# Mixer layer with convolution, gated linear attention and Strassen-form gated feed-forward

A Trainium2 kernel in Tile, and a series of changes to it. Each change is traced through the code, then its result is given.

The kernel takes 512 prompt columns and 8 sample columns (T = 520, two halves of 260) through a convolution and gated linear attention mixer and then a gated feed-forward network. Float32 operands of the large projections are split into F32R parts `hi` and `lo`, and each such product is three TensorE matmuls accumulated in PSUM. The feed-forward uses seven block products per group: 44 up tiles give `z` and `v`, `gate` makes `h` from them, and 5 × 4 down groups add onto the residual `acc`. The main loop does one product per step, finishes the previous one, prepares weights two ahead and resumes each `gate` at the offsets it yields. Dependencies tracked per tile supply the semaphores, while `in_order()` keeps TensorE, VectorE and ScalarE in code order.

## The inputs

The reference program's inputs, by name, type and shape:

~~~text
x_prompt: float32 [1, 512, 2048]
x_sample: float32 [8, 1, 2048]
state_conv: float32 [1, 8, 2, 1024]
state_gla: float32 [1, 8, 4, 128, 256]
state_ffn_conv: float32 [1, 8, 2, 5632]
norm_mix_g: float32 [1, 2048]
w_in: float32 [1, 2048, 6160]
conv_w: float32 [1, 3, 1024]
gate_w2: float32 [1, 16, 512]
gate_b: float32 [1, 512]
gla_norm_g: float32 [1, 1024]
w_out: float32 [1, 2048, 2048]
norm_ffn_g: float32 [1, 2048]
w_up: float32 [1, 2048, 11264]
ffn_conv_w: float32 [1, 3, 5632]
ffn_conv_b: float32 [1, 5632]
w_down: float32 [1, 5632, 2048]
final_norm_g: float32 [2048]
~~~

## The kernel

This version passes the check below. Parts that the changes do not touch are left out, as marked.

~~~python
from collections import deque
from contextlib import ExitStack
import concourse.bass as bass
import concourse.tile as tile
from concourse import mybir
from concourse.masks import make_identity
from concourse._compat import with_exitstack
F32 = mybir.dt.float32
F32R = mybir.dt.float32r
U8 = mybir.dt.uint8
AF = mybir.ActivationFunctionType
ALU = mybir.AluOpType
PSUM = bass.MemoryType.PSUM
DRAM = bass.MemoryType.DRAM
P = 128
D = 2048
KD = D // P
NP = 512
NS = 8
T = NP + NS
HT = T // 2
NH = 4
DV = 256
RANK = 16
FF = 5632
NF = FF // P
CH = 4
NCD = 5
EPS = 1e-6
QSCALE = 128 ** -0.5
TAU = 16.0
# ... lines 32 to 38 left out
):
# ... lines 40 to 43 left out
    cp = ctx.enter_context(tc.tile_pool(name="consts", bufs=1))
    wp = ctx.enter_context(tc.tile_pool(name="weights", bufs=3))
    tp = ctx.enter_context(tc.tile_pool(name="tmp", bufs=8))
    dp = ctx.enter_context(tc.tile_pool(name="scratch", bufs=1, space=DRAM))
    pctx = ctx.enter_context(ExitStack())
    mmp = pctx.enter_context(tc.tile_pool(name="mm", bufs=4, space=PSUM))
    class InOrder:
        engines = (nc.tensor.engine, nc.vector.engine, nc.scalar.engine)
        def __init__(self):
            self.count, self.last = len(self.all()), {}
        def all(self):
            return nc.cur_bb.bb.instructions
        def __call__(self):
            new = self.all()[self.count :]
            self.count += len(new)
            for i in new:
                if i.engine not in self.engines:
                    continue
                if i.engine in self.last:
                    tc.add_manual_dep(
# ... lines 64 to 70 left out
    def tmp():
        return tp.tile([P, T + 2], F32, tag="t", name="t")
    def two(ap):
        return ap.rearrange("p (a b) -> p a b", a=2)
    def load(w, k0, nk, c0, ncol):
        raw = wp.tile([P, 1024], F32, tag="raw", name="raw")[:, : nk * ncol]
        nc.sync.dma_start(
            raw.rearrange("p (k c) -> p k c", k=nk),
            w[k0 * P : (k0 + nk) * P, c0 : c0 + ncol].rearrange("(k p) c -> p k c", p=P),
        )
        return raw, nk
    def parts(raw, nk):
        n = raw.shape[1]
        hi = wp.tile([P, 1024], F32R, tag="hi", name="hi")[:, :n]
        lo = wp.tile([P, 1024], F32R, tag="lo", name="lo")[:, :n]
        nc.scalar.activation(hi, raw, AF.Copy)
        nc.vector.tensor_tensor(lo, raw, hi.bitcast(F32), op=ALU.subtract)
        return (
            hi.rearrange("p (k c) -> p k c", k=nk),
            lo.rearrange("p (k c) -> p k c", k=nk),
        )
    def piece(*where):
        return parts(*load(*where))
    def split(src, hi, lo, scale=None):
        if scale is None:
            nc.scalar.activation(hi, src, AF.Copy)
            nc.vector.tensor_tensor(lo, src, hi.bitcast(F32), op=ALU.subtract)
        else:
            nc.scalar.activation(hi, src, AF.Copy, scale=scale)
            nc.vector.scalar_tensor_tensor(
                lo, src, scale, hi.bitcast(F32), op0=ALU.mult, op1=ALU.subtract
            )
    def halves(t):
        return t[:, :HT], t[:, HT:T]
    def mm3(outs, lhs, acts, first, last):
        wh, wl = lhs
        xh, xl = acts
        for i, (w, x) in enumerate(((wh, xh), (wh, xl), (wl, xh))):
            for o, xx in zip(outs, x):
                nc.tensor.matmul(o, w, xx, start=first and i == 0, stop=last and i == 2)
    soon, queue = deque(), deque()
    def tick():
        if soon:
            soon.popleft()()
            return
        while queue:
            try:
                next(queue[0])
                return
            except StopIteration:
                queue.popleft()
    def drain():
        while soon or queue:
            tick()
    def new_mm():
        return [mmp.tile([P, 512], F32, tag="mm", name="mm") for _ in range(2)]
    def span(ps, w, acts, k0, pk0, nk, nkt):
        outs = [x[:, :HT] for x in ps]
        for k in range(k0, k0 + nk):
            mm3(outs, (w[0][:, k - pk0, :], w[1][:, k - pk0, :]), acts[k], k == 0, k == nkt - 1)
    def group(w, c0, acts):
        ps = new_mm()
        ws = [piece(w, k0, 8, c0, P) for k0 in (0, 8)]
        for k0 in range(0, KD, 4):
            span(ps, ws[k0 // 8], acts, k0, k0 // 8 * 8, 4, KD)
            tick()
        return ps
    idn = cp.tile([P, P], F32, name="idn")
    make_identity(nc, idn)
    ones = cp.tile([P, P], F32, name="ones")
    nc.vector.memset(ones, 1.0)
    eps_t = cp.tile([P, 1], F32, name="eps_t")
    nc.vector.memset(eps_t, EPS)
    actx = ctx.enter_context(ExitStack())
    bigA = actx.enter_context(tc.tile_pool(name="bigA", bufs=1, side="right"))
    bctx = ctx.enter_context(ExitStack())
    b12p = bctx.enter_context(tc.tile_pool(name="b12", bufs=1))
    QW = NP // 2 + NS
    def quarter(pool, tag, w=HT):
        return pool.tile([P, QW], F32R, tag=tag, name=tag)[:, :w]
    xa = []
    for k in range(KD):
        if k < KD // 2:
            xa.append([(quarter(bigA, f"x{s}{k}"), quarter(b12p, f"x{s}{k}b")) for s in "hl"])
        else:
            xa.append(
                [halves(bigA.tile([P, T], F32R, tag=f"x{s}{k}", name=f"x{s}{k}")) for s in "hl"]
            )
    xT_d = dp.tile([KD, P, T], F32, name="xT_d")
    x1_d = dp.tile([KD, P, T], F32, name="x1_d")
    o_d = dp.tile([NH * 2, P, T], F32, name="o_d")
    t_d = dp.tile([KD, P, T], F32, name="t_d")
    v_d = dp.tile([NH, NS, DV], F32, name="v_d")
    par = cp.tile([P, 68], F32, name="par")
    parf = cp.tile([P, 176], F32, name="parf")
    stc = cp.tile([P, 8, 16], F32, name="stc")
    stf = cp.tile([P, NF, 16], F32, name="stf")
    R = cp.tile([P, T], F32, name="R")
    glr = cp.tile([P, T], F32, tag="glr", name="glr")[:32, :]
# ... lines 170 to 172 left out
    fcw, fcb = parf[:, 0 : 3 * NF], parf[:, 3 * NF : 4 * NF]
    def ptt(out, a, b, op):
        nc.gpsimd.tensor_tensor(out, a, b, op=op)
    def newton(r, v, t, eng):
        eng.tensor_tensor(t, r, r, op=ALU.mult)
        eng.tensor_tensor(t, t, v, op=ALU.mult)
        eng.tensor_scalar(t, t, -0.5, 1.5, op0=ALU.mult, op1=ALU.add)
        eng.tensor_tensor(r, r, t, op=ALU.mult)
    def rsqrt(src, n, v, r, t, eng):
        nc.scalar.activation(v, src, AF.Identity, scale=1.0 / n, bias=eps_t)
        nc.scalar.activation(r, v, AF.Ln)
        nc.scalar.activation(r, r, AF.Exp, scale=-0.5)
        newton(r, v, t, eng)
    LEVELS = [64, 32, 16, 8, 4, 2, 1]
    masks = {}
    idn8 = cp.tile([P, P], U8, name="idn8")
    def make_masks(mkp):
        nc.vector.tensor_copy(idn8, idn)
        for s in LEVELS:
            mf = mkp.tile([P, P], F32, tag="mf", name="mf", bufs=2)
# ... lines 193 to 204 left out
            masks[s] = cp.tile([P, P], U8, name=f"mask{s}")
            nc.vector.tensor_copy(masks[s], mf)
    with ExitStack() as es:
        sp = es.enter_context(tc.tile_pool(name="start", bufs=1))
        tpp = es.enter_context(tc.tile_pool(name="startps", bufs=2, space=PSUM))
        def tps():
            return tpp.tile([P, 1024], F32, tag="tp", name="tp")
        wg = sp.tile([P, KD, P], F32R, name="wg")
        nc.gpsimd.memset(wg.bitcast(F32), 0.0)
        def low_rank_weights():
            raw = sp.tile([P, KD, RANK], F32, name="wgraw")
            nc.sync.dma_start(raw, w_in[:, 6144:6160].rearrange("(k p) c -> p k c", p=P))
            nc.scalar.activation(wg[:, :, 0:16], raw, AF.Copy)
            nc.vector.tensor_tensor(
                wg[:, :, 16:32], raw, wg[:, :, 0:16].bitcast(F32), op=ALU.subtract
            )
        def low_rank_gate(ps, k0, nk):
            for k in range(k0, k0 + nk):
                for j in range(2):
                    for b in range(2):
                        nc.tensor.matmul(
                            ps[b][:, :HT], wg[:, k, :], xa[k][j][b],
                            start=k == 0 and j == 0, stop=k == KD - 1 and j == 1,
                        )
        prow = sp.tile([68, P], F32, name="prow")
        xs = sp.tile([NS, D], F32, name="xs")
        xc = [[sp.tile([P, 4, P], F32, name=f"x0{j}") for j in range(4)]]
        xc += [sp.tile([P, 4, 512], F32, name=f"xc{c}") for c in range(1, 4)]
        def load_x(dst, f0):
            n = dst.shape[2]
            nc.sync.dma_start(dst, x_prompt[:, f0 : f0 + n].rearrange("(t p) f -> p t f", p=P))
        def x_part(k, t):
            c, j = k // 4, k % 4
            return xc[0][j][:, t, :] if c == 0 else xc[c][:, t, j * P : (j + 1) * P]
# ... lines 239 to 256 left out
        part = sp.tile([P, 4, 7], F32, name="part")
        parts_s = sp.tile([NS, 4], F32, name="parts_s")
        var = sp.tile([P, 5], F32, name="var")
        nc.vector.memset(var, float(D))
        gm = sp.tile([P, 16], F32, name="gm")
# ... lines 262 to 264 left out
        def x_tile(k):
            ps = tps()
            for t in range(4):
                nc.tensor.transpose(ps[:, t * P : (t + 1) * P], x_part(k, t), idn)
            nc.tensor.transpose(ps[:, NP:T], xs[:, k * P : (k + 1) * P], idn[:NS, :NS])
            for b in range(2):
                split(ps[:, b * HT : (b + 1) * HT], xa[k][0][b], xa[k][1][b], gm[:, k : k + 1])
            st = tmp()
            nc.vector.tensor_copy(st[:, :T], ps[:, :T])
            nc.sync.dma_start(xT_d[k], st[:, :T])
        srow = sp.tile([P, P], F32, name="srow")
        frow = sp.tile([64, 11 * P], F32, name="frow")
        prow2 = sp.tile([P, P], F32, name="prow2")
        prow3 = sp.tile([P, P], F32, name="prow3")
# ... lines 279 to 295 left out
        def param_columns():
            ps = tps()
            nc.tensor.transpose(ps[:, :68], prow, idn[:68, :68])
            nc.tensor.transpose(ps[:, 128:256], srow, idn)
            nc.tensor.transpose(ps[:, 512:600], prow2[:88, :], idn[:88, :88])
            nc.tensor.transpose(ps[:, 600:688], prow3[:88, :], idn[:88, :88])
            nc.vector.tensor_copy(par, ps[:, :68])
            nc.vector.tensor_copy(stc.rearrange("p a b -> p (a b)"), ps[:, 128:256])
            nc.vector.tensor_copy(parf, ps[:, 512:688])
        def state_columns():
            ps = tps()
            for j in range(11):
                nc.tensor.transpose(
                    ps[:, j * 64 : (j + 1) * 64], frow[:, j * P : (j + 1) * P], idn[:64, :64]
                )
            for g in range(4):
                nc.vector.tensor_copy(
                    stf[:, g * 11 : (g + 1) * 11, :],
                    ps[:, : 11 * 64].rearrange("p (j g r) -> p j g r", j=11, g=4)[:, :, g, :],
                )
# ... lines 316 to 350 left out
        rs, tn, vv = (sp.tile([P, 5], F32, name=f"rs{i}") for i in range(3))
# ... lines 352 to 357 left out
        for t in range(4):
            nc.tensor.matmul(
                ps[:, t * P : (t + 1) * P], rs[:, t : t + 1].to_broadcast([P, P]), idn,
                start=True, stop=True,
            )
        nc.tensor.matmul(
            ps[:, NP:T], rs[:NS, 4:5].to_broadcast([NS, P]), idn[:NS, :NS],
            start=True, stop=True,
        )
        nc.vector.tensor_copy(R, ps[:, :T])
        low_rank_gate(glr_ps, 12, 4)
        for o, ps, r in zip(halves(glr), glr_ps, halves(R)):
            nc.vector.tensor_tensor(o, ps[:32, :HT], r[:32, :], op=ALU.mult)
        make_masks(sp)
    msp = pctx.enter_context(tc.tile_pool(name="misc", bufs=4, space=PSUM))
    def bank():
        return msp.tile([P, 512], F32, tag="ms", name="ms")
    def evac(ps, out, r=R):
        for o, p, rr in zip(halves(out), ps, halves(r)):
            nc.vector.tensor_tensor(o, p[:, :HT], rr, op=ALU.mult)
    def conv_tap(c, z, w, taps, j, bias=None):
        tap = w[:, 2 * taps + j : 2 * taps + j + 1]
        if bias is None:
            nc.vector.tensor_scalar(c[:, :T], z[:, 2:], tap, None, op0=ALU.mult)
        else:
            nc.scalar.activation(c[:, :T], z[:, 2:], AF.Identity, scale=tap, bias=bias)
    def conv_rest(c, z, w, taps, j, st):
        tap = lambda i: w[:, i * taps + j : i * taps + j + 1]
        for i in (1, 0):
            nc.vector.scalar_tensor_tensor(
                c[:, :NP], z[:, i : i + NP], tap(i), c[:, :NP], op0=ALU.mult, op1=ALU.add
            )
            nc.vector.scalar_tensor_tensor(
                c[:, NP:T], st[:, i::2], tap(i), c[:, NP:T], op0=ALU.mult, op1=ALU.add
            )
    def conv(z, w, taps, j, st):
        c = tmp()
        conv_tap(c, z, w, taps, j)
        conv_rest(c, z, w, taps, j, st)
        return c
    def rsqrt_sums(src):
        pss = []
        for b in range(2):
            pss.append(bank())
            nc.tensor.matmul(
                pss[b][:, :HT], ones, src[:, b * HT : (b + 1) * HT], start=True, stop=True
            )
        return pss
    def rsqrt_rest(pss, n, out):
        v, t = tmp()[:, :T], tmp()[:, :T]
        for ps, vv in zip(pss, halves(v)):
            nc.scalar.activation(vv, ps[:, :HT], AF.Identity, scale=1.0 / n, bias=eps_t)
        nc.scalar.activation(out, v, AF.Ln)
        yield
        nc.scalar.activation(out, out, AF.Exp, scale=-0.5)
        newton(out, v, t, nc.gpsimd)
        yield
    def rsqrt_wide(src, n, out):
        for _ in rsqrt_rest(rsqrt_sums(src), n, out):
            pass
    zp = actx.enter_context(tc.tile_pool(name="zpads", bufs=1, side="right"))
    yt1 = actx.enter_context(tc.tile_pool(name="yt1", bufs=1, side="right"))
    zpad = [zp.tile([P, T + 2], F32, name=f"zpad{i}") for i in range(2)]
    for z in zpad:
        nc.vector.memset(z[:, 0:2], 0.0)
    zcount = [0]
    last = [None]
    def next_z():
        zcount[0] += 1
        return zpad[zcount[0] % 2]
    def keep_last(z, j, n, new_p, new_s, get=bank):
        jj = j % n
        if jj == 0:
            last[0] = zp.tile([P, 10, n], F32, tag=f"last{n}", name="last", bufs=2)
        nc.gpsimd.tensor_copy(last[0][:, :, jj], z[:, NP:])
        if jj == n - 1:
            lt, c0 = last[0], (j - n + 1) * P
            def out():
                ps = get()
                nc.tensor.transpose(
                    ps[: 10 * n, :P], lt.rearrange("p r j -> p (r j)"), idn
                )
                flat = zp.tile([110, P], F32, tag="flat", name="flat", bufs=2)
                nc.scalar.activation(flat[: 10 * n, :], ps[: 10 * n, :P], AF.Copy)
                for r in range(10):
                    dst = new_p[0, 0, r] if r < 2 else new_s[0, r - 2, 1]
                    nc.sync.dma_start(
                        dst[c0 : c0 + n * P].rearrange("(j p) -> j p", p=P),
                        flat[r * n : (r + 1) * n, :],
                    )
            soon.append(lambda: None)
            soon.append(out)
    with ExitStack() as mix:
        slots = [None] * KD
        def slot(k):
            return [slots[k].tile([P, T], F32R, tag=f"y{s}{k}", name=f"y{s}{k}") for s in "hl"]
        slots[:4] = [yt1] * 4
        ym = [slot(k) for k in range(4)]
        def conv_tile(j):
            ps = group(w_in, 1024 + j * P, xa)
            cgr = tmp()
            evac(ps, cgr[:, :T])
            ps = group(w_in, 2048 + j * P, xa)
            hr = tmp()
            evac(ps, hr[:, :T])
            z = next_z()
            ptt(z[:, 2:], cgr[:, :T], hr[:, :T], ALU.mult)
            keep_last(z, j, 8, new_conv_p, new_conv_s)
            c = conv(z, cw, 8, j, stc[:, j, :])
            ps = group(w_in, j * P, xa)
            bgr, ya = tmp(), tmp()
            evac(ps, bgr[:, :T])
            nc.vector.tensor_tensor(ya[:, :T], bgr[:, :T], c[:, :T], op=ALU.mult)
            split(ya[:, :T], ym[j][0], ym[j][1])
        with ExitStack() as gl:
            gp = gl.enter_context(tc.tile_pool(name="gla", bufs=1))
            at = gp.tile([P, 4, P], F32, name="at")
            nc.gpsimd.memset(at, 0.0)
            qm = gp.tile([P, NS, 32], F32, name="qm")
            nc.gpsimd.memset(qm, 0.0)
            sel = gp.tile([P, NS], F32, name="sel")
            nc.gpsimd.memset(sel, 0.0)
            for j in range(4):
                nc.gpsimd.affine_select(
                    out=sel, in_=sel, compare_op=ALU.not_equal, fill=1.0,
                    base=-32 * j, pattern=[[-1, NS]], channel_multiplier=1,
                )
            w2s = gp.tile([32, 512], F32, name="w2s")
            for i in range(2):
                nc.sync.dma_start(w2s[16 * i : 16 * (i + 1), :], gate_w2[0])
            done = [0]
            def v_rows(v, vt, d, c0, n):
                pb = bank()
                for c in range(c0, c0 + n):
                    nc.tensor.transpose(
                        pb[:, (c - c0) * P : (c - c0 + 1) * P], v[:, c * P : (c + 1) * P], idn
                    )
                nc.scalar.activation(
                    vt[:, c0 : c0 + n, d * P : (d + 1) * P],
                    pb[:, : n * P].rearrange("p (c k) -> p c k", c=n), AF.Copy,
                )
            def v_samples(v, h):
                ps = bank()
                for d in range(2):
                    nc.tensor.transpose(ps[:NS, d * P : (d + 1) * P], v[d][:, NP:T], idn)
                vss = gp.tile([NS, DV], F32, tag="vss", name="vss")
                nc.scalar.activation(vss, ps[:NS, :DV], AF.Copy)
                nc.sync.dma_start(v_d[h], vss)
            def gla_head(h, q, k, vt):
# ... lines 507 to 522 left out
                bc = gp.tile([P, 4, P], F32, tag="bc", name="bc")
# ... lines 524 to 528 left out
                asm = gp.tile([P, NS], F32, tag="asm", name="asm", bufs=2)
# ... lines 530 to 536 left out
                def level(s):
# ... lines 538 to 541 left out
                    e = gp.tile([P, NP], F32, tag="e", name="e", bufs=2)
                    L = gp.tile([P, NP], F32, tag="L", name="L", bufs=2)
# ... lines 544 to 554 left out
                def scores(lhs, rhs, mask):
                    pb = bank()
                    for c in range(4):
                        nc.tensor.matmul(
                            pb[:, c * P : (c + 1) * P], lhs[:, c, :], rhs[:, c, :],
                            start=True, stop=True,
                        )
                    nc.vector.copy_predicated(
                        at, mask[:, None, :].to_broadcast([P, 4, P]),
                        pb.rearrange("p (c i) -> p c i", c=4),
                    )
                def sample_pair(b0):
                    s0 = gp.tile([P, 2, DV], F32, tag="s0", name="s0", bufs=2)
# ... lines 568 to 570 left out
                    vb = gp.tile([P, 2, DV], F32, tag="vb", name="vb", bufs=2)
# ... lines 572 to 585 left out
                def sample_out(b0, s0):
                    for i in range(2):
                        b = b0 + i
                        j = b % 4
                        nc.tensor.matmul(
                            pos[32 * j : 32 * (j + 1), :DV], qm[:, b, :], s0[:, i, :],
                            start=b < 4, stop=b >= 4, tile_position=(0, 32 * j),
                        )
# ... lines 594 to 618 left out
                for i, s in enumerate(LEVELS):
                    L = Ls[i].rearrange("p (c i) -> p c i", c=4)
# ... lines 621 to 627 left out
                    if i == len(LEVELS) - 3:
                        qb = gp.tile([P, 4, P], F32, tag="qb", name="qb")
                        nc.scalar.activation(qb, bc, AF.Exp, scale=1.0 / TAU)
                        ec = gp.tile([P, 4], F32, tag="ec", name="ec")
                        nc.gpsimd.tensor_copy(ec, qb[:, :, P - 1])
                        kc = gp.tile([P, 4, P], F32, tag="e", name="kc", bufs=2)
# ... lines 634 to 639 left out
                    if i == 6:
                        os_ = gp.tile([P, DV], F32, tag="os", name="os")
                        nc.scalar.activation(os_, pos[:, :DV], AF.Copy)
                    yield
                o = gp.tile([P, 2, T], F32, tag="o", name="o")
# ... lines 645 to 647 left out
                kt = gp.tile([P, 4, P], F32, tag="L", name="kt", bufs=2)
# ... lines 649 to 659 left out
                S = gp.tile([P, DV], F32, tag="S", name="S")
# ... lines 661 to 702 left out
            for h in range(NH):
                ps = group(w_in, 3584 + h * P, xa) if h else first[0]
                k = gp.tile([P, T], F32, tag="qk", name="k", bufs=5)
# ... lines 706 to 708 left out
                q = gp.tile([P, T], F32, tag="qk", name="q", bufs=5)
# ... lines 710 to 713 left out
                vt = gp.tile([P, 4, DV], F32, tag="vt", name="vt", bufs=2)
                v = []
                for d in range(2):
                    ps = group(w_in, 4096 + h * DV + d * P, xa)
                    t = gp.tile([P, T], F32, tag="v", name="v", bufs=2)
# ... lines 719 to 728 left out
        slots[4:] = [yctx.enter_context(tc.tile_pool(name="yt2", bufs=1, side="right"))] * 12
# ... lines 730 to 744 left out
        ssq = cp.tile([P, T], F32, tag="glr", name="ssq")
        xq = {}
        half = {}
        def quarter_sums(k, t21, t34):
            (b11, b12), (b21, b22) = half[k], half[k + 8]
            (t2, t1), (t3, t4) = halves(t21), halves(t34)
            nc.vector.tensor_tensor(t1, b11, b12, op=ALU.subtract)
            nc.vector.scalar_tensor_tensor(t2, t1, -1.0, b22, op0=ALU.mult, op1=ALU.subtract)
            nc.vector.tensor_tensor(t3, b22, b12, op=ALU.subtract)
            nc.vector.scalar_tensor_tensor(t4, t2, -1.0, b21, op0=ALU.mult, op1=ALU.subtract)
        def projected(m, ps, xt):
# ... lines 756 to 764 left out
            else:
                q = [bigA.tile([P, T], F32R, tag=f"x{s}{m}", name=f"x{s}{m}") for s in "hl"]
# ... lines 767 to 769 left out
        def kept(m, xt):
            nc.gpsimd.dma_start(x1_d[m], xt[:, :T])
            if m == 0:
                nc.scalar.activation(ssq, xt[:, :T], AF.Square)
            else:
                sq = tmp()
                nc.scalar.activation(sq[:, :T], xt[:, :T], AF.Square)
                ptt(ssq, ssq, sq[:, :T], ALU.add)
        def sums_parts(k, src):
            q = slot(k)
            split(src, *q)
            for j, x in enumerate(zip(*(halves(y) for y in q))):
                xq[(4, 5, 6, 7)[2 * (k // 8) + j], k % 8] = list(x)
        def load_sums(k):
            t = tmp()[:, :T]
            nc.sync.dma_start(t, t_d[k])
            sums_parts(k, t)
        LK = KD // 2 - 1
# ... lines 788 to 805 left out
        for k0 in range(0, KD, 4):
            raw = wp.tile([P, 1024], F32, tag="raw", name="raw")
# ... lines 808 to 830 left out
    wxp = wx.enter_context(tc.tile_pool(name="sums", bufs=2))
    for dst, src in ((new_conv_s, state_conv), (new_ffn_s, state_ffn_conv)):
        nc.gpsimd.dma_start(dst[0, :, 0, :], src[0, :, 1, :])
    ORDER = (1, 5, 6, 2, 7, 3, 4)
    INPUT = {1: 1, 2: 2, 3: 3, 4: 7, 5: 5, 6: 4, 7: 6}
    PLACE = {6: 0, 5: 1, 7: 2, 4: 3, 2: 4, 3: 5, 1: 6}
    NG = KD // 4
    def up_source(t, m, k):
        c0 = (m - 1) * FF + t * P
        return w_up[(k - 1) * 1024 : k * 1024, c0 : c0 + P].rearrange("(k p) c -> p k c", p=P)
    def down_source(c, g, m, k):
        c0 = (4 * g + 2 * (m - 1)) * P
        return w_down[8 * c * P : 8 * (c + 1) * P, c0 : c0 + 2 * P].rearrange(
            "(i t p) c -> t p i c", t=2, p=P
        )[k - 1]
    def weights(source, *where):
        raw, s = {}, wxp.tile([P, 1024], F32, tag="s", name="s", bufs=1)
        for m, k in ((1, 1), (2, 1), (2, 2), (1, 2)):
            w = (wp if m == 1 else wxp).tile(
# ... lines 850 to 854 left out
        def plus(out, x, y):
            return lambda: nc.vector.tensor_tensor(out, x, y, op=ALU.add)
        src = {
            1: raw[1, 1], 2: raw[1, 2], 3: s, 4: raw[2, 2], 5: s, 6: s, 7: raw[2, 1],
        }
# ... lines 860 to 862 left out
        }
        return dict(src=src, sums=sums, bank={}, used=set())
    order = [("up", (t,), r) for t in range(NF) for r in (ORDER if t else (1, 2, 5, 6, 4, 7, 3))]
    NU = len(order)
    order += [("down", (c, g), r) for c in range(NCD) for g in range(NG) for r in ORDER]
    groups = list(dict.fromkeys((kind, at) for kind, at, _ in order))
    state, his, los = {}, {}, {}
    def begin(n):
        kind, at = groups[n]
        state[at] = weights(up_source if kind == "up" else down_source, *at)
    def prepare(i):
        def sum_next():
            if i + 1 < len(order):
                _, at, r = order[i + 1]
                if r in state[at]["sums"]:
                    state[at]["sums"][r]()
        if i >= len(order):
            return
        in_place = i + 1 < len(order) and order[i + 1][2] == 6
        _, at, r = order[i]
        src = state[at]["src"][r]
        his[i] = wp.tile([P, 1024], F32R, tag="hi", name="hi")
        nc.scalar.activation(his[i], src, AF.Copy)
        if not in_place:
            sum_next()
        los[i] = wp.tile([P, 1024], F32R, tag="lo", name="lo")
        nc.vector.tensor_tensor(los[i], src, his[i].bitcast(F32), op=ALU.subtract)
        if in_place:
            sum_next()
    def minus(out, ps, x):
        nc.vector.scalar_tensor_tensor(out, ps, -1.0, x, op0=ALU.mult, op1=ALU.subtract)
    def add(out, x, y):
        nc.vector.tensor_tensor(out, x, y, op=ALU.add)
    BANK = {1: "a", 6: "a", 7: "a", 4: "a", 5: "c", 2: "e", 3: "f"}
    BANK0 = {1: "a", 2: "e", 5: "c", 3: "c", 6: "b", 7: "b", 4: "d"}
    def mm_bank():
        return mmp.tile([P, 512], F32, tag="mm", name="mm")
    def up_product(i):
        _, (t,), r = order[i]
        st = state[t,]
        b = (BANK if t else BANK0)[r]
        if b not in st["bank"]:
            st["bank"][b] = (mm_bank if t or b in "bcd" else bank)()[:, :HT]
        wh, wl = (x.rearrange("p (k c) -> p k c", k=8) for x in (his.pop(i), los.pop(i)))
        for k in range(8):
            xh, xl = xq[INPUT[r], k]
            for j, (w, x) in enumerate(((wh, xh), (wh, xl), (wl, xh))):
                nc.tensor.matmul(
                    st["bank"][b], w[:, k, :], x, start=b not in st["used"] and k == 0 and j == 0,
                    stop=k == 7 and j == 2, skip_group_check=True,
                )
        st["used"].add(b)
    def copied(st, b):
        st["bank"][b] = bank()[:, :HT]
        st["used"].add(b)
        nc.scalar.activation(st["bank"][b], st["bank"]["a"], AF.Copy)
    def up_finish(i):
        _, (t,), r = order[i]
        st = state[t,]
        bk = st["bank"]
        if r == 1:
            st["z"] = next_z()
        z1, z2 = st["z"][:, 2 : 2 + HT], st["z"][:, 2 + HT : 2 + T]
        if r == 7:
            st["v"] = tmp()
            v1, v2 = halves(st["v"][:, :T])
        if not t:
            if r == 1:
                st["c"] = tmp()[:, :HT]
                nc.scalar.activation(st["c"], bk["a"], AF.Copy)
            elif r == 2:
                add(z1, bk["e"], st["c"])
            elif r == 6:
                st["u"] = halves(tmp()[:, :T])
                add(st["u"][0], bk["b"], st["c"])
            elif r == 7:
                u3 = st["u"][1]
                add(u3, bk["b"], st["c"])
                minus(v2, bk["c"], u3)
                minus(v1, bk["d"], u3)
            elif r == 3:
                add(z2, bk["c"], st["u"][0])
        elif r == 1:
            copied(st, "e")
        elif r == 6:
            copied(st, "f")
        elif r == 5:
            st["c"] = tmp()[:, :HT]
            nc.scalar.activation(st["c"], bk["c"], AF.Copy)
        elif r == 2:
            nc.vector.tensor_tensor(z1, bk["e"], R[:, :HT], op=ALU.mult)
        elif r == 7:
            minus(v2, bk["a"], st["c"])
        elif r == 3:
            add(z2, bk["f"], st["c"])
            nc.vector.tensor_tensor(z2, z2, R[:, HT:], op=ALU.mult)
            keep_last(st["z"], t, 11, new_ffn_p, new_ffn_s, mm_bank)
        elif r == 4:
            nc.scalar.activation(st["v"][:, :HT], bk["a"], AF.Copy, scale=-1.0)
    def stored(src, dst):
        n = src.shape[1]
        hi = wxp.tile([P, T], F32R, tag="fh", name="fh")[:, :n]
        lo = src.bitcast(F32R)
        split(src, hi, lo)
        for d, x in zip(dst, (hi, lo)):
            if len(d.shape) == 3:
                x = two(x)
                d = d.rearrange("f p c -> p f c")
            nc.gpsimd.dma_start(d, x)
    def gate(t):
        st = state.pop((t,))
        z, v = st["z"], st["v"]
        if not t:
            nc.vector.tensor_tensor(z[:, 2 : 2 + T], z[:, 2 : 2 + T], R, op=ALU.mult)
            keep_last(z, t, 11, new_ffn_p, new_ffn_s, mm_bank)
        c = tmp()
        conv_tap(c, z, fcw, NF, t, fcb[:, t : t + 1])
        conv_rest(c, z, fcw, NF, t, stf[:, t, :])
        yield 1
        s = tmp()
        nc.scalar.activation(s[:, :T], c[:, :T], AF.Silu)
        ptt(s[:, :T], s[:, :T], R, ALU.mult)
        yield 3
        h = tmp()[:, :T]
        nc.vector.tensor_tensor(h, v[:, :T], s[:, :T], op=ALU.mult)
        yield 4
        if t >= NF - CH:
            stored(h, hl_d[t - NF + CH])
            return
        if t % 2 == 0:
            even[t] = h
            return
        he, dst = even.pop(t - 1), f_d[t // 8]
        i = t // 2 % 4
        t21, t34 = tmp()[:, :T], tmp()[:, :T]
        (b11, b12), (b21, b22), (t2, t1), (t3, t4) = map(halves, (he, h, t21, t34))
        nc.vector.tensor_tensor(t1, b11, b12, op=ALU.subtract)
        minus(t2, t1, b22)
        nc.vector.tensor_tensor(t3, b22, b12, op=ALU.subtract)
        minus(t4, t2, b21)
        yield 8
        stored(b11, [dst[6, x, i] for x in range(2)])
        yield 10
        stored(t21, [dst[0:2, x, i] for x in range(2)])
        yield 11
        stored(t34, [dst[2:4, x, i] for x in range(2)])
        stored(h, [dst[4:6, x, i] for x in range(2)])
    f_d = [dp.tile([7, 2, 4, P, HT], F32R, name=f"f_d{c}") for c in range(NCD)]
    hl_d = [[dp.tile([P, T], F32R, name=f"h{s}_d{t}") for s in "hl"] for t in range(CH)]
    even = {}
    def two_banks(name):
        return dnp[0].tile([P, 1024], F32, tag=name, name=name)
    def inner(ps):
        return ps.rearrange("p (m c) -> p m c", m=2)[:, :, :HT]
    def load_form(c, j):
        home = (7 * c + j) % 8
        parts_ = []
        for x in range(2):
            tiles = []
            for q in range(2):
                t = slots[2 * home + q].tile(
                    [P, T], F32R, tag=f"y{'hl'[x]}{2 * home + q}", name="form"
                )
                nc.gpsimd.dma_start(
                    two(t), f_d[c][PLACE[ORDER[j]], x, 2 * q : 2 * q + 2].rearrange("i p c -> p i c")
                )
                tiles += halves(t)
            parts_.append(tiles)
        xd[c, ORDER[j]] = list(zip(*parts_))
    def load_residual(g):
        for q in range(4):
            m, b = 4 * g + 2 * (q // 2), q % 2
            n = 4 * g + q
            acc[g, q] = bigA.tile([P, T], F32, tag=f"x{'hl'[n % 2]}{8 + n // 2}", name="acc")
            nc.gpsimd.dma_start(
                two(acc[g, q]),
                x1_d[m : m + 2, :, b * HT : (b + 1) * HT].rearrange("m p c -> p m c"),
            )
    def load_last():
        for i in range(CH):
            for b, (t0, n) in enumerate(PARTS):
                q = []
                for x in range(2):
                    t = quarter(bigA, f"x{'hl'[x]}{2 * i + b}", QW)[:, :n]
                    nc.gpsimd.dma_start(t, hl_d[i][x][:, t0 : t0 + n])
                    q.append([t])
                hs[b].append(q)
    PARTS = [(256, 264), (0, 256)]
    hs = [[], []]
    xd, acc, h5, dnp = {}, {}, {}, []
    def down_product(i):
        _, (c, g), r = order[i]
        st = state[c, g]
        b = BANK[r]
        if b not in st["bank"]:
            st["bank"][b] = two_banks("xy"[(g + (b == "c")) % 2])
        ps = inner(st["bank"][b])
        wh, wl = (x.rearrange("p (k c) -> p k c", k=4) for x in (his.pop(i), los.pop(i)))
        for k in range(4):
            xh, xl = xd[c, r][k]
            for m in range(2):
                for j, (w, x) in enumerate(((wh, xh), (wh, xl), (wl, xh))):
                    nc.tensor.matmul(
                        ps[:, m, :], w[:, k, m * P : (m + 1) * P], x,
                        start=b not in st["used"] and k == 0 and j == 0,
                        stop=k == 3 and j == 2, skip_group_check=True,
                    )
        st["used"].add(b)
    def down_finish(i):
        _, (c, g), r = order[i]
        st = state[c, g]
        bk = st["bank"]
        def onto(q, b, op=ALU.add):
            a = two(acc[g, q])
            nc.vector.tensor_tensor(a, a, inner(bk[b]), op=op)
        if r in (1, 6):
            b = "e" if r == 1 else "f"
            bk[b] = seeded.pop(b) if b in seeded else two_banks(b)
            st["used"].add(b)
            nc.scalar.activation(inner(bk[b]), inner(bk["a"]), AF.Copy)
        elif r == 5:
            if c == 0:
                pool, tag, w = ((cp, "glr", T), (cp, "R", T), (zp, "zpad0", T + 2),
                                (zp, "zpad1", T + 2))[g]
                h5[g] = pool.tile([P, w], F32, tag=tag, name="h5")[:, :T]
                nc.scalar.activation(two(h5[g]), inner(bk["c"]), AF.Copy)
            else:
                nc.vector.tensor_tensor(two(h5[g]), two(h5[g]), inner(bk["c"]), op=ALU.add)
            if c == NCD - 1:
                ptt(acc[g, 1], acc[g, 1], h5[g], ALU.add)
                ptt(acc[g, 3], acc[g, 3], h5[g], ALU.subtract)
        elif r == 2:
            onto(0, "e")
# ... lines 1096 to 1104 left out
    prepare(1)
    steps, seeded = [], {}
    for i, (kind, at, r) in enumerate(order):
        j, n = i % 7, i // 7
        if j == 0 and n + 1 < len(groups):
            begin(n + 1)
        if i:
            (up_finish if i <= NU else down_finish)(i - 1)
        if i == NU:
            pctx.close()
            dnp.append(pctx.enter_context(tc.tile_pool(name="down", bufs=1, space=PSUM)))
            seeded = {b: two_banks(b) for b in "ef"}
        (up_product if kind == "up" else down_product)(i)
        if i == NU:
            x = xd[0, 1][0][0]
            for ps in seeded.values():
                for m in range(2):
                    nc.tensor.matmul(inner(ps)[:, m, :], x[:, :P], x, start=True, stop=True)
        prepare(i + 2)
        if 1 <= n <= NF and j == 0:
            steps.append([gate(n - 1), i, 0])
        for s in list(steps):
            while s and s[1] + s[2] <= i:
                s[2] = next(s[0], None)
                if s[2] is None:
                    steps.remove(s)
                    s = None
        tick()
        if i == 2:
            factors = rsqrt_rest(rsqrt_sums(ssq), D, R)
        if i in (3, 4):
            next(factors)
        if kind == "up" and n == NF - 1:
            if j == 4:
                for x in range(4):
# ... lines 1140 to 1142 left out
        if kind == "down":
            c, g = at
            if c == 0 and j == 0:
                if g == 0:
                    load_residual(0)
                    for x in (4, 5, 6):
                        load_form(0, x)
            if c == 0 and j == 3 and g + 1 < NG:
                load_residual(g + 1)
            if c + 1 < NCD:
                if g == 1 and j == 1:
                    load_form(c + 1, 0)
                if g == NG - 1 and j >= 1:
                    load_form(c + 1, j)
            elif g == 0 and j == 1:
                load_last()
        in_order()
    down_finish(len(order) - 1)
    in_order()
    assert not steps and not even
    pctx.close()
    mmp = pctx.enter_context(tc.tile_pool(name="mm", bufs=4, space=PSUM))
    msp = pctx.enter_context(tc.tile_pool(name="misc", bufs=4, space=PSUM))
    yctx.close()
    fp = ctx.enter_context(tc.tile_pool(name="fin", bufs=1, side="right"))
    gf = fp.tile([P, D], F32, name="gf")
    nc.gpsimd.dma_start(gf, final_norm_g.partition_broadcast(P))
    def half(b, tiles):
        t0, n = PARTS[b]
        fin = fp.tile([P, len(tiles), D], F32, name="y")
        sums = fp.tile([P, 3, 4], F32, tag="sums", name="sums", bufs=2)
        nc.vector.memset(sums, 1.0)
        pt, outs = [None], {}
        def rows(m):
            if m % 4 == 0:
                pt[0] = [bank() for _ in tiles]
            out = outs.pop(m)
            for i, (u0, un) in enumerate(tiles):
                nc.tensor.transpose(
                    pt[0][i][:un, (m % 4) * P : (m % 4 + 1) * P],
                    out[:, u0 - t0 : u0 - t0 + un], idn,
                )
            if m % 4 == 3:
                b = m // 4
                for i, (u0, un) in enumerate(tiles):
                    junk = tmp()
                    nc.scalar.activation(
                        junk[:un, :512], pt[0][i][:un, :], AF.Square,
# ... lines 1191 to 1196 left out
        for m2 in range(0, KD, 2):
            wh, wl = piece(w_down, NF - CH, CH, m2 * P, 2 * P)
            for m in (m2, m2 + 1):
                ps = mm_bank()
# ... lines 1201 to 1216 left out
        def finish():
            rows(KD - 1)
            var, vv, rs, tn = (
                fp.tile([P, 3], F32, tag=f"fin{i}", name="fin", bufs=2) for i in range(4)
# ... lines 1221 to 1236 left out
_INS = [
# ... lines 1238 to 1241 left out
_OUTS = [
# ... lines 1243 to 1245 left out
def kernel(**inputs):
# ... lines 1247 to 1253 left out
    for name in _INS:
        a = _np.ascontiguousarray(inputs[name])
        arrays[f"in_{name}_dram"] = a
        args.append(
            nc.dram_tensor(
# ... lines 1259 to 1261 left out
    for i, shape in enumerate(_OUTS):
        args.append(
            nc.dram_tensor(f"out_{i}_dram", shape, _mybir.dt.float32, kind="ExternalOutput").ap()
# ... lines 1265 to 1270 left out
~~~

## The check

Each version is built for the chip and then run in the instruction-level simulator with its race detector on. The run must end, and the outputs must be finite and agree with the reference within bounds. A version can fail by a data race (a PSUM bank conflict among them), a semaphore race, a deadlock, NaN or inf, wrong values, a read of memory that it has not written, or a refusal by the build. The simulator fills memory that was never written with NaN and refuses most reads of bytes that still belong to an earlier tile. Tile gives a tile its slot at its first write; tiles of one tag take their slots in the order in which the code first writes them, while other ready work may be reordered; a deadlock over slots is found when the kernel is built.

## Change 1, to the kernel above

~~~diff
--- before.py
+++ after.py
@@ -425,15 +425,18 @@
     def next_z():
         zcount[0] += 1
         return zpad[zcount[0] % 2]
-    def keep_last(z, j, n, new_p, new_s, get=bank):
+    def keep_last(z, j, n, new_p, new_s, get=None):
         jj = j % n
         if jj == 0:
             last[0] = zp.tile([P, 10, n], F32, tag=f"last{n}", name="last", bufs=2)
-        nc.gpsimd.tensor_copy(last[0][:, :, jj], z[:, NP:])
+        if get:
+            nc.scalar.activation(last[0][:, :, jj], z[:, NP:], AF.Copy)
+        else:
+            nc.gpsimd.tensor_copy(last[0][:, :, jj], z[:, NP:])
         if jj == n - 1:
             lt, c0 = last[0], (j - n + 1) * P
             def out():
-                ps = get()
+                ps = (get or bank)()
                 nc.tensor.transpose(
                     ps[: 10 * n, :P], lt.rearrange("p r j -> p (r j)"), idn
                 )
@@ -938,8 +941,8 @@
             elif r == 7:
                 u3 = st["u"][1]
                 add(u3, bk["b"], st["c"])
-                minus(v2, bk["c"], u3)
-                minus(v1, bk["d"], u3)
+                add(v2, bk["c"], u3)
+                add(v1, bk["d"], u3)
             elif r == 3:
                 add(z2, bk["c"], st["u"][0])
         elif r == 1:
@@ -952,19 +955,18 @@
         elif r == 2:
             nc.vector.tensor_tensor(z1, bk["e"], R[:, :HT], op=ALU.mult)
         elif r == 7:
-            minus(v2, bk["a"], st["c"])
+            add(v2, bk["a"], st["c"])
         elif r == 3:
             add(z2, bk["f"], st["c"])
             nc.vector.tensor_tensor(z2, z2, R[:, HT:], op=ALU.mult)
             keep_last(st["z"], t, 11, new_ffn_p, new_ffn_s, mm_bank)
         elif r == 4:
-            nc.scalar.activation(st["v"][:, :HT], bk["a"], AF.Copy, scale=-1.0)
+            nc.scalar.activation(st["v"][:, :HT], bk["a"], AF.Copy)
     def stored(src, dst):
         n = src.shape[1]
         hi = wxp.tile([P, T], F32R, tag="fh", name="fh")[:, :n]
-        lo = src.bitcast(F32R)
-        split(src, hi, lo)
-        for d, x in zip(dst, (hi, lo)):
+        split(src, hi, src.bitcast(F32R))
+        for d, x in zip(dst, (hi.bitcast(F32), src)):
             if len(d.shape) == 3:
                 x = two(x)
                 d = d.rearrange("f p c -> p f c")
@@ -981,10 +983,11 @@
         yield 1
         s = tmp()
         nc.scalar.activation(s[:, :T], c[:, :T], AF.Silu)
-        ptt(s[:, :T], s[:, :T], R, ALU.mult)
+        yield 2
+        nc.vector.tensor_tensor(v[:, :T], v[:, :T], R, op=ALU.mult)
         yield 3
         h = tmp()[:, :T]
-        nc.vector.tensor_tensor(h, v[:, :T], s[:, :T], op=ALU.mult)
+        nc.vector.scalar_tensor_tensor(h, v[:, :T], -1.0, s[:, :T], op0=ALU.mult, op1=ALU.mult)
         yield 4
         if t >= NF - CH:
             stored(h, hl_d[t - NF + CH])
@@ -1006,9 +1009,10 @@
         stored(t21, [dst[0:2, x, i] for x in range(2)])
         yield 11
         stored(t34, [dst[2:4, x, i] for x in range(2)])
+        yield 15
         stored(h, [dst[4:6, x, i] for x in range(2)])
-    f_d = [dp.tile([7, 2, 4, P, HT], F32R, name=f"f_d{c}") for c in range(NCD)]
-    hl_d = [[dp.tile([P, T], F32R, name=f"h{s}_d{t}") for s in "hl"] for t in range(CH)]
+    f_d = [dp.tile([7, 2, 4, P, HT], F32, name=f"f_d{c}") for c in range(NCD)]
+    hl_d = [[dp.tile([P, T], F32, name=f"h{s}_d{t}") for s in "hl"] for t in range(CH)]
     even = {}
     def two_banks(name):
         return dnp[0].tile([P, 1024], F32, tag=name, name=name)
@@ -1023,8 +1027,9 @@
                 t = slots[2 * home + q].tile(
                     [P, T], F32R, tag=f"y{'hl'[x]}{2 * home + q}", name="form"
                 )
-                nc.gpsimd.dma_start(
-                    two(t), f_d[c][PLACE[ORDER[j]], x, 2 * q : 2 * q + 2].rearrange("i p c -> p i c")
+                nc.sync.dma_start(
+                    two(t.bitcast(F32)),
+                    f_d[c][PLACE[ORDER[j]], x, 2 * q : 2 * q + 2].rearrange("i p c -> p i c"),
                 )
                 tiles += halves(t)
             parts_.append(tiles)
@@ -1034,7 +1039,7 @@
             m, b = 4 * g + 2 * (q // 2), q % 2
             n = 4 * g + q
             acc[g, q] = bigA.tile([P, T], F32, tag=f"x{'hl'[n % 2]}{8 + n // 2}", name="acc")
-            nc.gpsimd.dma_start(
+            nc.sync.dma_start(
                 two(acc[g, q]),
                 x1_d[m : m + 2, :, b * HT : (b + 1) * HT].rearrange("m p c -> p m c"),
             )
@@ -1044,7 +1049,7 @@
                 q = []
                 for x in range(2):
                     t = quarter(bigA, f"x{'hl'[x]}{2 * i + b}", QW)[:, :n]
-                    nc.gpsimd.dma_start(t, hl_d[i][x][:, t0 : t0 + n])
+                    nc.gpsimd.dma_start(t.bitcast(F32), hl_d[i][x][:, t0 : t0 + n])
                     q.append([t])
                 hs[b].append(q)
     PARTS = [(256, 264), (0, 256)]
~~~

The change drops the negations when `v` is written, applies -1.0 and `R` to `v` in `gate`, copies FFN `last` rows on ScalarE, keeps `f_d` and `hl_d` as F32, moves loads to `nc.sync`, and delays `stored(h)`. Two things are to be checked: whether every writer of `v` agrees with `gate` on sign and scale, and whether `h` can hold its `tmp` slot until that store.

`v` has four writers: for tile 0 `add(v2, bk["c"], u3)` and `add(v1, bk["d"], u3)`, for later tiles `add(v2, bk["a"], st["c"])` and the plain copy at `r == 4`. Each is the exact negative of the write it replaces. `gate` starts at step G = 7(t + 1), after the last of them, multiplies `v` by `R` once at G+2, and forms `h` with factor -1.0 and an `s` that no longer carries `R`. The product is the old `h`: one sign, one `R`, both halves alike.

`tmp` has 8 slots. For odd t up to 39, `h` is written at G+3 and now last read at G+15. At G+8 `he`, `h`, `t21`, `t34` and the next tile's `v`, `c`, `s` are live, seven tiles. At G+10 they are `h`, `t21`, `t34`, the next tile's `v`, `s`, `h` and one `st["c"]`, again seven. `t21` and `t34` end by G+11, so the longer hold meets at most five live tiles.

The last such store falls at step 295, before the down phase at 308. F32 views on both sides copy without a cast, so `nc.sync` may load them.

Verdict: it passes the check.

Result: the version passed the check.

## Change 2, to the kernel above

~~~diff
--- before.py
+++ after.py
@@ -952,7 +952,7 @@
         elif r == 2:
             nc.vector.tensor_tensor(z1, bk["e"], R[:, :HT], op=ALU.mult)
         elif r == 7:
-            minus(v2, bk["a"], st["c"])
+            add(v2, bk["a"], st["c"])
         elif r == 3:
             add(z2, bk["f"], st["c"])
             nc.vector.tensor_tensor(z2, z2, R[:, HT:], op=ALU.mult)
~~~

For tiles after the first, `up_finish` at `r == 7` now writes `v2` as the sum of `bk["a"]` and `st["c"]`, where it wrote the negated sum. Two things are to be checked: whether `v2` has the sign that `gate` expects when it multiplies `v` by `s`, and whether both halves of `st["v"]` follow one sign convention, the `r == 4` write included.

In the kernel above, `gate` forms `h` as `v` times `s`, and `s` is the Silu value times `R`, with no sign of its own. It is therefore written for a `v2` equal to -(`bk["a"]` + `st["c"]`), which is what `minus` produced. With `add`, `v2` is the positive sum for tiles 1 to 43, and `gate` is unchanged, so columns 260 to 519 of `h` come out negated.

The other half is still written at `r == 4` with `scale=-1.0`, so it keeps the old convention. One `st["v"]` now holds a negated first half and an unnegated second half. Tile 0 takes its own branch and still uses `minus` for both.

`h` goes on through the block differences, `f_d` and `hl_d`, all linear in it. For 43 of 44 tiles the feed-forward term of prompt columns 260 to 511 and of the eight sample columns enters the residual with reversed sign. `z` never reads `v`, so the saved convolution rows stay right while both main outputs are wrong.

Verdict: it gives wrong values.

Result: the version gave wrong values.

~~~text
output 0 (1, 512, 2048): relative error 1.186e+00 (under 2e-2 is asked for); farthest at (0, 338, 1664): -10.585729598999023 for 12.044214248657227
output 1 (8, 1, 2048): relative error 1.395e+00 (under 2e-2 is asked for); farthest at (3, 0, 578): 6.949045658111572 for -9.725566864013672
output 2 (1, 1, 2, 1024): relative error 6.173e-07 (under 2e-2 is asked for); farthest at (0, 0, 0, 218): -4.870114803314209 for -4.870110511779785
output 3 (1, 1, 4, 128, 256): relative error 2.532e-06 (under 2e-2 is asked for); farthest at (0, 0, 2, 15, 116): 10.78022575378418 for 10.780295372009277
output 4 (1, 1, 2, 5632): relative error 2.733e-06 (under 2e-2 is asked for); farthest at (0, 0, 0, 786): 3.6209559440612793 for 3.6209897994995117
[cut]
~~~

## Change 3, to the kernel above

~~~diff
--- before.py
+++ after.py
@@ -1113,13 +1113,14 @@
         if i == NU:
             pctx.close()
             dnp.append(pctx.enter_context(tc.tile_pool(name="down", bufs=1, space=PSUM)))
-            seeded = {b: two_banks(b) for b in "ef"}
+            for b in "ef":
+                seeded[b] = two_banks(b)
+                for m in range(2):
+                    x = xd[0, 1][0][0]
+                    nc.tensor.matmul(
+                        inner(seeded[b])[:, m, :], x[:, :P], x, start=True, stop=True
+                    )
         (up_product if kind == "up" else down_product)(i)
-        if i == NU:
-            x = xd[0, 1][0][0]
-            for ps in seeded.values():
-                for m in range(2):
-                    nc.tensor.matmul(inner(ps)[:, m, :], x[:, :P], x, start=True, stop=True)
         prepare(i + 2)
         if 1 <= n <= NF and j == 0:
             steps.append([gate(n - 1), i, 0])
~~~

The two seeding matmuls of each `seeded` bank pair now follow its `two_banks` call directly and precede the first `down_product`, where they followed it. Two things are to be checked: whether `xd[0, 1][0][0]` is loaded and PSUM of the closed pools is free when the seeds run, and whether the seeds leave the `e` and `f` banks so that copied values are later accumulated onto.

In step `i == NU` the first product is `r` = 1 of group (0, 0), and `down_product` reads `xd[0, 1][0]` itself in that step. The entry the seeds use is thus present at this point, and their read waits for its load as the product's does. `pctx.close()` and the opening of `down` still come first. That pool has tags x, y, e and f with `bufs=1`, two banks each, which is all 8 banks. The product writes x, so seeds in e and f contend with it for no slot.

Each seed writes 260 columns of one bank with `start=True`. The Trainium skill, page "PSUM — Partial Sum Buffer", states that such a matmul clears written-bits only in its own bank, sets them on the columns it writes, and that ScalarE writes leave them alone. The first product's start clears bank bits in x alone. The copies into e and f come at steps NU+1 and NU+3, and `st["used"]` makes products 2 and 3 run without start, so they add onto the copied values.

Verdict: it passes the check.

Result: the version passed the check.

## Change 4, to the kernel above

~~~diff
--- before.py
+++ after.py
@@ -958,7 +958,7 @@
             nc.vector.tensor_tensor(z2, z2, R[:, HT:], op=ALU.mult)
             keep_last(st["z"], t, 11, new_ffn_p, new_ffn_s, mm_bank)
         elif r == 4:
-            nc.scalar.activation(st["v"][:, :HT], bk["a"], AF.Copy, scale=-1.0)
+            nc.scalar.activation(st["v"][:, :HT], bk["a"], AF.Copy)
     def stored(src, dst):
         n = src.shape[1]
         hi = wxp.tile([P, T], F32R, tag="fh", name="fh")[:, :n]
~~~

At `r == 4`, `up_finish` now copies `bk["a"]` into the first half of `st["v"]` without the factor `scale=-1.0`. Two things are to be checked: whether the first half of `st["v"]` has the sign that `gate` expects in `h`, and whether it agrees in sign with the second half, which `minus(v2, bk["a"], st["c"])` writes.

Product 4 is the last of `ORDER`, and its finish runs in step 7(t + 1), just before `gate` starts in that step. In the kernel above that finish stores -`bk["a"]` as the first half of `v`, and `gate` multiplies it by `s`, which carries only Silu and `R`. Nothing after the copy supplies a sign: `h` is `v` times `s`, and `stored` only splits it. With the factor gone, columns 0 to 259 of `h` are negated for tiles 1 to 43.

The second half is still `minus(v2, bk["a"], st["c"])`, the negated sum read two products earlier. The halves of one `st["v"]` now disagree in sign: the second is what `gate` needs, the first its opposite. Tile 0 writes both halves at `r == 7` and is untouched.

The block differences and the down products are linear in `h`. The feed-forward term of prompt columns 0 to 259 therefore enters the residual reversed for 43 of 44 tiles. The eight samples sit in columns 512 to 519 and keep their values, so the prompt output alone is wrong.

Verdict: it gives wrong values.

Result: the version gave wrong values.

~~~text
output 0 (1, 512, 2048): relative error 1.200e+00 (under 2e-2 is asked for); farthest at (0, 225, 1805): -12.54299545288086 for 10.426365852355957
output 1 (8, 1, 2048): relative error 1.481e-06 (under 2e-2 is asked for); farthest at (4, 0, 738): 1.665267825126648 for 1.6652464866638184
output 2 (1, 1, 2, 1024): relative error 6.173e-07 (under 2e-2 is asked for); farthest at (0, 0, 0, 218): -4.870114803314209 for -4.870110511779785
output 3 (1, 1, 4, 128, 256): relative error 2.532e-06 (under 2e-2 is asked for); farthest at (0, 0, 2, 15, 116): 10.78022575378418 for 10.780295372009277
output 4 (1, 1, 2, 5632): relative error 2.733e-06 (under 2e-2 is asked for); farthest at (0, 0, 0, 786): 3.6209559440612793 for 3.6209897994995117
[cut]
~~~

## Change 5, to the kernel above

~~~diff
--- before.py
+++ after.py
@@ -433,7 +433,7 @@
         if jj == n - 1:
             lt, c0 = last[0], (j - n + 1) * P
             def out():
-                ps = get()
+                ps = (get or bank)()
                 nc.tensor.transpose(
                     ps[: 10 * n, :P], lt.rearrange("p r j -> p (r j)"), idn
                 )
@@ -938,8 +938,8 @@
             elif r == 7:
                 u3 = st["u"][1]
                 add(u3, bk["b"], st["c"])
-                minus(v2, bk["c"], u3)
-                minus(v1, bk["d"], u3)
+                add(v2, bk["c"], u3)
+                add(v1, bk["d"], u3)
             elif r == 3:
                 add(z2, bk["c"], st["u"][0])
         elif r == 1:
~~~

The change lets `out` in `keep_last` fall back to `bank` when `get` is empty, and for the first FFN tile replaces `minus` by `add` in writing `v2` and `v1`. Two things are to be checked: whether `(get or bank)()` gives each caller of `keep_last` the same PSUM pool as before, and whether the first tile's `v` has the sign that `gate` expects.

`keep_last` still has the default `get=bank`. The mixer's call in `conv_tile` passes nothing and gets `bank`, and the feed-forward calls pass `mm_bank`. Both are functions and so true, hence `(get or bank)()` calls the same one as `get()`, and each transpose draws on the same pool as before.

For tile 0 at `r == 7`, bank c holds product 5, bank d product 4, and `u3` the sum of products 1, 6 and 7. The kernel above wrote -(c + `u3`) and -(d + `u3`); the diff writes the positive sums. `gate(0)` multiplies `z` by `R` and forms `h` as `v` times `s`, with no sign added. All 520 columns of tile 0's `h` are thus negated, while tiles 1 to 43 still go through `minus` and `scale=-1.0`.

`even[0]` keeps this `h`, and `gate(1)` takes it as `he`, so b11 and b12 carry the wrong sign into `t21`, `t34` and `f_d`. 128 of 5632 channels are subtracted where they should be added, in prompt and sample columns alike, so both outputs are wrong.

Verdict: it gives wrong values.

Result: the version gave wrong values.

~~~text
output 0 (1, 512, 2048): relative error 2.479e-01 (under 2e-2 is asked for); farthest at (0, 18, 500): 1.8063141107559204 for 6.444046974182129
output 1 (8, 1, 2048): relative error 2.094e-01 (under 2e-2 is asked for); farthest at (3, 0, 360): -1.4509143829345703 for -4.1357879638671875
output 2 (1, 1, 2, 1024): relative error 6.173e-07 (under 2e-2 is asked for); farthest at (0, 0, 0, 218): -4.870114803314209 for -4.870110511779785
output 3 (1, 1, 4, 128, 256): relative error 2.532e-06 (under 2e-2 is asked for); farthest at (0, 0, 2, 15, 116): 10.78022575378418 for 10.780295372009277
output 4 (1, 1, 2, 5632): relative error 2.733e-06 (under 2e-2 is asked for); farthest at (0, 0, 0, 786): 3.6209559440612793 for 3.6209897994995117
[cut]
~~~

## Change 6, on top of change 1

~~~diff
--- before.py
+++ after.py
@@ -1027,9 +1027,8 @@
                 t = slots[2 * home + q].tile(
                     [P, T], F32R, tag=f"y{'hl'[x]}{2 * home + q}", name="form"
                 )
-                nc.sync.dma_start(
-                    two(t.bitcast(F32)),
-                    f_d[c][PLACE[ORDER[j]], x, 2 * q : 2 * q + 2].rearrange("i p c -> p i c"),
+                nc.gpsimd.dma_start(
+                    two(t), f_d[c][PLACE[ORDER[j]], x, 2 * q : 2 * q + 2].rearrange("i p c -> p i c")
                 )
                 tiles += halves(t)
             parts_.append(tiles)
~~~

`load_form` now issues its loads from `nc.gpsimd`, with the F32R tile `t` as destination and F32 `f_d` as source, in place of `nc.sync` with an F32 view. Two things are to be checked: whether a DMA from F32 to F32R is accepted on that queue and preserves the stored parts, and whether each load still waits for the `stored` writes to `f_d`.

`stored` splits each source into `hi`, which ScalarE writes as F32R, and `lo`, which VectorE writes through `src.bitcast(F32R)`. It sends both to `f_d` through F32 views, so the DRAM words are F32R values held as F32. The Trainium skill, page "DMA: Bandwidth & Descriptors", states that a DMA with a float32r destination always casts and that casts belong to the GpSimd queue. The new load is issued there, so it is legal. A number that is already an F32R value converts to itself, and the shapes are unchanged: `two(t)` is [128, 2, 260], matched by the rearranged slice.

`f_d` is a DRAM tile, so each load depends on the stores that wrote its slice and waits for their completion, whichever queue issues it. In code order the latest store is `stored(h)` of tile 39: its `gate` begins at step 280 and reaches yield 15 at step 295. The printed `load_form(0, x)` calls begin at step 308, and those for c + 1 follow. Every slice is complete before it is read, and the products see the same parts.

Verdict: it passes the check.

Result: the version passed the check.

## Change 7, on top of change 3

~~~diff
--- before.py
+++ after.py
@@ -1123,13 +1123,14 @@
         (up_product if kind == "up" else down_product)(i)
         prepare(i + 2)
         if 1 <= n <= NF and j == 0:
-            steps.append([gate(n - 1), i, 0])
+            steps.append([gate(n - 1), i])
         for s in list(steps):
-            while s and s[1] + s[2] <= i:
-                s[2] = next(s[0], None)
-                if s[2] is None:
+            while s[1] <= i:
+                d = next(s[0], None)
+                if d is None:
                     steps.remove(s)
-                    s = None
+                    break
+                s[1] = i - i % 7 + d if d < 7 else i - i % 7 + d
         tick()
         if i == 2:
             factors = rsqrt_rest(rsqrt_sums(ssq), D, R)
~~~

The step loop now schedules each resumption of `gate` relative to the group in progress, `i - i % 7 + d`, where it counted from the step at which that gate began. Two things are to be checked: whether yields of 8 and above resume early enough for the `tmp` tiles they hold to free their slots, and whether every `stored` write precedes the `load_form` that reads it.

`gate` yields 1, 3, 4, 8, 10, 11 from its start G, a multiple of 7. Up to 8 the new base is still G. At G+8 it is G+7, so 10 becomes G+17; there it is G+14, so 11 becomes G+25. An odd tile keeps `t21` to G+17 and `t34` and `h` to G+25.

At step 38 tile 1 (G = 14) holds `h` and `t34` until 39; tile 3 (G = 28) holds `h`, `t21`, `t34`; tile 4 holds `v`, `s`; tile 5 holds `st["c"]` until 41. That fills all 8 `tmp` slots, and `gate(4)` must write a ninth tile, `h`. That write itself frees `v` and `s`. The earliest other release needs `split`'s subtraction at 39, which `in_order()` queues behind it on VectorE. The circle is closed.

VectorE makes no further `los`, so the up products stop. The `q` tiles they read keep their `bigA` slots, and `acc`, asking for the same tags, waits too. Stores still precede loads: tile 39 would end at 305, and `f_d[4]` is read after 308.

Verdict: it deadlocks.

Result: the version deadlocked.

~~~text
DeadlockException: Deadlock detected!
Tile acc_20589 (needed by I-20590, InstDMACopy from kernel.py::1037) is waiting for a slot of tag 'xh8' of pool 'bigA' (bufs=1); all of that tag's slots are held by xh8_7615.
Tile acc_20591 (needed by I-20592, InstDMACopy from kernel.py::1037) is waiting for a slot of tag 'xl8' of pool 'bigA' (bufs=1); all of that tag's slots are held by xl8_7616.
Tile acc_20593 (needed by I-20594, InstDMACopy from kernel.py::1037) is waiting for a slot of tag 'xh9' of pool 'bigA' (bufs=1); all of that tag's slots are held by xh9_7871.
Tile acc_20595 (needed by I-20596, InstDMACopy from kernel.py::1037) is waiting for a slot of tag 'xl9' of pool 'bigA' (bufs=1); all of that tag's slots are held by xl9_7872.
[cut]
~~~

## Change 8, on top of change 1

~~~diff
--- before.py
+++ after.py
@@ -1039,7 +1039,7 @@
             m, b = 4 * g + 2 * (q // 2), q % 2
             n = 4 * g + q
             acc[g, q] = bigA.tile([P, T], F32, tag=f"x{'hl'[n % 2]}{8 + n // 2}", name="acc")
-            nc.sync.dma_start(
+            nc.gpsimd.dma_start(
                 two(acc[g, q]),
                 x1_d[m : m + 2, :, b * HT : (b + 1) * HT].rearrange("m p c -> p m c"),
             )
@@ -1049,7 +1049,7 @@
                 q = []
                 for x in range(2):
                     t = quarter(bigA, f"x{'hl'[x]}{2 * i + b}", QW)[:, :n]
-                    nc.gpsimd.dma_start(t.bitcast(F32), hl_d[i][x][:, t0 : t0 + n])
+                    nc.gpsimd.dma_start(t, hl_d[i][x][:, t0 : t0 + n])
                     q.append([t])
                 hs[b].append(q)
     PARTS = [(256, 264), (0, 256)]
~~~

`load_residual` now issues its loads from `nc.gpsimd`, and `load_last` loads F32 `hl_d` straight into the F32R tile `t` without the F32 view. Two things are to be checked: whether the `acc` loads on that queue still follow the `x1_d` writes and precede their use, and whether a DMA from F32 to F32R is accepted there and preserves the stored parts.

`kept` writes `x1_d[m]` and `load_residual` reads it back as F32 into F32, a plain copy that either queue can issue. `x1_d` is a DRAM tile, so the read waits for that write's completion rather than for its place on a queue. `load_residual(0)` comes in step 308, after the last up product in step 307, so the former holders of those `bigA` tags have had their up reads. `onto(0, "e")` first uses the tiles in step 312. Each later group is loaded at `j == 3` of the group before and first used eight steps on.

`hl_d` is filled by `stored` for tiles 40 to 43, the last in step 312, while `load_last` runs at c = 4, g = 0, `j == 1`, which is step 421. The Trainium skill, page "DMA: Bandwidth & Descriptors", places a cast, which any float32r destination implies, on the GpSimd queue, and the load is issued there. Both parts were written through F32R outputs before they were stored, so converting them to F32R again leaves each value as it was. The final products receive the same `hi` and `lo`.

Verdict: it passes the check.

Result: the version passed the check.

## Change 9, on top of change 3

~~~diff
--- before.py
+++ after.py
@@ -921,14 +921,13 @@
         st = state[t,]
         bk = st["bank"]
         if r == 1:
-            st["z"] = next_z()
+            st["z"], st["c"] = next_z(), tmp()[:, :HT]
         z1, z2 = st["z"][:, 2 : 2 + HT], st["z"][:, 2 + HT : 2 + T]
         if r == 7:
             st["v"] = tmp()
             v1, v2 = halves(st["v"][:, :T])
         if not t:
             if r == 1:
-                st["c"] = tmp()[:, :HT]
                 nc.scalar.activation(st["c"], bk["a"], AF.Copy)
             elif r == 2:
                 add(z1, bk["e"], st["c"])
@@ -947,7 +946,6 @@
         elif r == 6:
             copied(st, "f")
         elif r == 5:
-            st["c"] = tmp()[:, :HT]
             nc.scalar.activation(st["c"], bk["c"], AF.Copy)
         elif r == 2:
             nc.vector.tensor_tensor(z1, bk["e"], R[:, :HT], op=ALU.mult)
~~~

`up_finish` now calls `tmp()` for `st["c"]` at `r == 1` for every tile, where tiles after the first called it at `r == 5`; the writes stay where they were. Two things are to be checked: whether the earlier call leaves the order in which `tmp` tiles take slots free of deadlock, and whether `st["c"]` is written before each read and keeps its slot until the last.

For a tile t after the first, the call now comes in step 7t + 1 and the first write stays at `r == 5`, in step 7t + 2. Between them `gate(t - 1)` writes its `s`. A slot is given at the first write, so `s` takes its slot before `st["c"]`, the order the writes had in the version it starts from; the early call holds nothing. Of 8 `tmp` slots at most seven are live. With G the start of an odd tile's `gate`, the peak at G+10 is `h`, `t21`, `t34`, the next tile's `v`, `s`, `h` and one `st["c"]`. No first write is left without a slot.

With `ORDER = (1, 5, 6, 2, 7, 3, 4)`, the ScalarE copy at `r == 5` fills the 260 columns before `minus` at `r == 7` and `add` at `r == 3` read them. `state` keeps one entry per tile, so the next tile's call replaces nothing. Tile 0 still writes at `r == 1` and reads at `r` 2, 6 and 7. Each tile is released only after its last reader.

Verdict: it passes the check.

Result: the version passed the check.
